# A change to a kernel

A Trainium2 kernel in Tile for eight cores. Each change is traced through the code before it is run; then its result is given, and at the end why.

## The inputs

From the reference program:

~~~python
D_MODEL = 1024
BATCH = 1
SEQ = 256
DEPTH = 1
GMLP_WIDTH = D_MODEL
GMLP_GROUPS = 4
GMLP_CHUNK = 128
N_HEADS = 8
HEAD_DIM = D_MODEL // N_HEADS
ATTN_WIDTH = N_HEADS * HEAD_DIM
MOBA_BLOCK = 256
MOBA_TOPK = 3
MOBA_QCHUNK = 16
N_EXPERTS = 32
TOP_K = 4
D_EXPERT = D_MODEL
SWIGLU_LIMIT = 7.0
SWIGLU_ALPHA = 1.702
MOE_BLOCK = 256
LN_EPS = 1e-5
DEEPNORM_ALPHA = (2 * DEPTH) ** 0.25
DEEPNORM_BETA = (8 * DEPTH) ** -0.25
IN_SPLITS = (GMLP_WIDTH, GMLP_WIDTH, ATTN_WIDTH, ATTN_WIDTH, ATTN_WIDTH, D_MODEL, D_MODEL)
IN_COLS = sum(IN_SPLITS)
kernel_name = "hybrid_gmlp_moba_moe_deepnorm"
_drawn_inputs = setup_float32
def setup_float32(seed: int = 0) -> dict:
    key = jax.random.key(0)
    ks = jax.random.split(key, 24)
    f32 = jnp.float32
    def nrm(k, shape, scale):
        return jax.random.normal(k, shape, f32) * scale
    D, L, E, F = D_MODEL, DEPTH, N_EXPERTS, D_EXPERT
    C, G = GMLP_CHUNK, GMLP_GROUPS
    return {
        "x": nrm(ks[0], (BATCH, SEQ, D), 1.0),
        "ln_in_g": 1.0 + nrm(ks[1], (D,), 0.02),
        "ln_in_b": nrm(ks[2], (D,), 0.02),
        "w_in": nrm(ks[3], (L, D, IN_COLS), D ** -0.5),
        "gmlp_ln_g": 1.0 + nrm(ks[4], (L, GMLP_WIDTH), 0.02),
        "gmlp_ln_b": nrm(ks[5], (L, GMLP_WIDTH), 0.02),
        "w_spatial": nrm(ks[6], (L, G, C, C), C ** -0.5),
        "b_spatial": 1.0 + nrm(ks[7], (L, G, C), 0.02),
        "w_branch_a": nrm(ks[8], (L, GMLP_WIDTH, D), GMLP_WIDTH ** -0.5),
        "w_branch_b": nrm(ks[9], (L, ATTN_WIDTH, D), ATTN_WIDTH ** -0.5),
        "w_out": nrm(ks[10], (L, D, D), DEEPNORM_BETA * D ** -0.5),
        "ln_mix_g": 1.0 + nrm(ks[11], (L, D), 0.02),
        "ln_mix_b": nrm(ks[12], (L, D), 0.02),
        "w_router": nrm(ks[13], (L, D, E), D ** -0.5),
        "b_router": nrm(ks[14], (L, E), 0.01),
        "w_up": nrm(ks[15], (L, E, D, 2 * F), D ** -0.5),
        "b_up": nrm(ks[16], (L, E, 2 * F), 0.01),
        "w_down": nrm(ks[17], (L, E, F, D), DEEPNORM_BETA * F ** -0.5),
        "b_down": nrm(ks[18], (L, E, D), 0.01),
        "ln_ffn_g": 1.0 + nrm(ks[19], (L, D), 0.02),
        "ln_ffn_b": nrm(ks[20], (L, D), 0.02),
    }
def setup_float32(seed=0):
    import zlib
    import numpy as np
    out = dict(_drawn_inputs(seed))
    spreads = {}
    factors = {'gmlp_ln_g': 74.075,
     'gmlp_ln_b': 79.767,
     'b_spatial': 58.538,
     'b_router': 3.477,
     'b_up': 8.0,
     'b_down': 8.0,
     'ln_ffn_g': 23.04,
     'ln_ffn_b': 23.807}
    for name, (base, spread) in spreads.items():
        noise = np.random.default_rng([zlib.crc32(name.encode()), seed]).standard_normal(out[name].shape)
        drawn = base * np.exp(spread * noise) if base else spread * noise
        out[name] = __import__('jax').numpy.asarray(drawn.astype(out[name].dtype))
    for name, factor in factors.items():
        out[name] = (out[name] * factor).astype(out[name].dtype)
    return out
def setup_inputs():
    return {k: jnp.asarray(v).astype(jnp.bfloat16) for k, v in setup_float32(0).items()}
~~~

## The kernel

This version passes the check below. Parts that the changes do not touch are left out, as marked.

~~~python
from concourse import mybir
import concourse.bass as bass
C8 = ("core_a", "core_b", "hbm")
C4 = ("core_a", "core_b")
GROUPS = [list(range(8))]
BF = mybir.dt.bfloat16
FH = mybir.dt.float16
F32 = mybir.dt.float32
I32 = mybir.dt.int32
ALU = mybir.AluOpType
ACTF = mybir.ActivationFunctionType
ET = mybir.EngineType
AX = mybir.AxisListType
EPS = 1e-5
ALPHA = 2.0 ** 0.25
YS = 1.0 / 64.0
DEPTH = 4
NWARM = 13
def input_shard_spec():
    return {
        "gmlp_ln_g": (None, C8),
        "gmlp_ln_b": (None, C8),
# ... lines 23 to 32 left out
    }
def kernel(tc, ins, outs):
    nc = tc.nc
    v, s, g, pe, sy = nc.vector, nc.scalar, nc.gpsimd, nc.tensor, nc.sync
    with (
        tc.sbuf_pool(name="wts", bufs=1) as wp,
        tc.sbuf_pool(name="keep", bufs=1) as kp,
        tc.sbuf_pool(name="work", bufs=2) as rp,
        tc.psum_pool(name="ps", bufs=1) as pp,
    ):
        _body(tc, nc, v, s, g, pe, sy, wp, kp, rp, pp, ins, outs)
def _body(tc, nc, v, s, g, pe, sy, wp, kp, rp, pp, ins, outs):
    KB = 1024
    def PA():
        return pp.tile([128, 512], F32, name="pa", tag="A", bufs=4)
    def PB(dt=F32):
        return pp.tile([128, 2048 // mybir.dt.size(dt)], dt, name="pb", tag="B", bufs=4)
    def K(shape, dt, name):
        return kp.tile(shape, dt, name=name)
    def nbytes(shape, dt):
        n = mybir.dt.size(dt)
        for d in shape[1:]:
            n *= d
        return (n + 31) // 32 * 32
    off = [144 * KB]
    off2 = [144 * KB]
    def EA(shape, dt, name):
        off[0] -= nbytes(shape, dt)
        assert off[0] >= 96 * KB, off[0]
        return wp.tile(shape, dt, name=name, offset=off[0])
    def EB(shape, dt, name):
        off2[0] -= nbytes(shape, dt)
        assert off2[0] >= 124 * KB, off2[0]
        return wp.tile(shape, dt, name=name, offset=off2[0])
# ... lines 67 to 71 left out
        sy.dma_start(out=xt[t][:], in_=x[t * 128:(t + 1) * 128, :])
    rows = EA([81, 128], BF, "rows")
    NT = 7
    win = EA([128, 8, 896], BF, "win")
    wv = ins["w_in"][0].rearrange("(k p) c -> p k c", p=128)
    for i in range(4):
        sy.dma_start(out=win[:, 2 * i:2 * i + 2, :], in_=wv[:, 2 * i:2 * i + 2, :])
    wb = EA([128, 8, 128], BF, "wb")
    xo = EA([128, 256], BF, "xo")
    def xo_load(t):
        sy.dma_start(
            out=xo[t * 64:(t + 1) * 64, :],
            in_=x[bass.ds(pid * 16 + t * 128, 16), :].rearrange("p (q c) -> q p c", q=4),
        )
    s.dma_start(out=rows[0:8, :], in_=ins["ln_in_g"][:].rearrange("(k c) -> k c", c=128))
    s.dma_start(out=rows[8:16, :], in_=ins["ln_in_b"][:].rearrange("(k c) -> k c", c=128))
    s.dma_start(out=rows[16:80, :], in_=ins["b_up"][0].rearrange("e (j c) -> (e j) c", c=128))
    s.dma_start(out=rows[80:81, :], in_=ins["gmlp_ln_g"][:, :])
    wsp = EA([128, 128], BF, "wsp")
    crow = EA([1, 256], BF, "crow")
    grow = EA([4, 6, 256], BF, "grow")
    wr = EA([128, 8, 32], BF, "wr")
    br = EA([1, 32], BF, "br")
    bd = K([4, 1024], BF, "bd")
    wa = EA([128, 8, 128], BF, "wa")
    wo = EA([128, 1024], BF, "wo")
    sy.dma_start(out=wb[:], in_=ins["w_branch_b"][0].rearrange("(p k) c -> p k c", k=8))
    s.dma_start(out=wr[:], in_=ins["w_router"][0].rearrange("(k p) e -> p k e", p=128))
    def grow_load(en, i):
        k = ("ln_in_g", "ln_in_b", "ln_mix_g", "ln_mix_b", "ln_ffn_g", "ln_ffn_b")[i]
        a = ins[k][:] if len(ins[k].shape) == 1 else ins[k][0]
        en.dma_start(out=grow[:, i, :], in_=a.rearrange("(q c) -> q c", q=4))
    sy.dma_start(out=wsp[:], in_=ins["w_spatial"][0, 0])
    sy.dma_start(out=wa[:], in_=ins["w_branch_a"][0].rearrange("(p k) c -> p k c", k=8))
    grow_load(sy, 4)
    sy.dma_start(out=wo[:], in_=ins["w_out"][0])
    grow_load(sy, 5)
    xo_load(0)
    xo_load(1)
    ident = K([128, 128], FH, "ident")
    v.memset(ident[:], 0.0)
    g.affine_select(out=ident[:], in_=ident[:], compare_op=ALU.not_equal, fill=1.0, base=0, pattern=[[-1, 128]], channel_multiplier=1)
    identb = K([128, 128], BF, "identb")
    v.tensor_copy(out=identb[:], in_=ident[:])
    mhalf = K([128, 2], F32, "mhalf")
    v.memset(mhalf[:], -0.5)
    junk = K([128, 1], F32, "junk")
    v.memset(junk[:], 0.0)
    s.activation(out=junk[:], in_=junk[:], func=ACTF.Gelu)
    mneg = K([128, 128], BF, "mneg")
    v.memset(mneg[:], 0.0)
    g.affine_select(out=mneg[:], in_=mneg[:], compare_op=ALU.is_ge, fill=1e30, base=0, pattern=[[-1, 128]], channel_multiplier=1)
    wz = wp.tile([128, 512], BF, name="wz", offset=0)
    v.memset(wz[:], 0.0)
    pw = PA()
    for _ in range(NWARM):
        pe.matmul(pw[:], lhsT=wz[:, 0:128], rhs=wz[:], start=True, stop=True)
    stream = []
    Wg, Wu, Wd = {}, {}, {}
    def pace():
        n = len(stream)
        if n > 1:
            tc.add_manual_dep(
                stream[-1].ins,
                stream[n - 2].ins.name,
                mybir.DependencyInfo(mybir.DependencyClass.NoSync, mybir.DependencyReason.DATA),
                reason="order",
            )
        if n > DEPTH:
            tc.add_manual_dep(
                stream[-1].ins,
                stream[n - 1 - DEPTH].ins.name,
                mybir.DependencyInfo(mybir.DependencyClass.Sync, mybir.DependencyReason.DATA),
                reason="pace",
            )
    def load_expert(e):
        base = (e % 3) * 48 * KB
        up = ins["w_up"][0, e].rearrange("(k p) (h c n) -> p k h c n", p=128, h=2, c=4)
        fine = e < 2
        for c in range(4):
            for h, W in ((0, Wg), (1, Wu)):
                t = wp.tile([128, 8, 256], BF, name=f"w{h}{e}_{c}", offset=base + (2 * c + h) * 4 * KB)
                W[e, c] = t
                for k in ((0, 4), (4, 8)) if fine else ((0, 8),):
                    stream.append(sy.dma_start(out=t[:, k[0]:k[1], :], in_=up[:, k[0]:k[1], h, c, :]))
                    pace()
        if e == 3:
            for hh in range(2):
                for i in range(2):
                    t = wp.tile([128, 4, 512], BF, name=f"wd{e}_{hh}{i}", offset=base + (32 + (2 * hh + i) * 4) * KB)
                    src = ins["w_down"][0, e, i * 512:(i + 1) * 512, hh * 512:(hh + 1) * 512].rearrange("(j p) n -> p j n", p=128)
                    for j in range(4):
                        Wd[e, 4 * i + j, hh] = t[:, j, :]
                    for j in ((0, 2), (2, 4)) if hh and i else ((0, 4),):
                        stream.append(sy.dma_start(out=t[:, j[0]:j[1], :], in_=src[:, j[0]:j[1], :]))
                        pace()
            return
        for i in range(4):
            t = wp.tile([128, 2, 1024], BF, name=f"wd{e}_{i}", offset=base + (32 + i * 4) * KB)
            for j in range(2):
                for hh in range(2):
                    Wd[e, 2 * i + j, hh] = t[:, j, hh * 512:(hh + 1) * 512]
            for j in ((0, 1), (1, 2)) if fine else ((0, 2),):
                stream.append(
                    sy.dma_start(
                        out=t[:, j[0]:j[1], :],
                        in_=ins["w_down"][0, e, i * 256 + j[0] * 128:i * 256 + j[1] * 128, :].rearrange("(j p) n -> p j n", p=128),
                    )
                )
                pace()
    st_m = K([128, 2, 2], F32, "st_m")
    st_r = K([128, 8, 4], F32, "st_r")
# ... lines 184 to 187 left out
    p_m = EB([128, 2, 1024], FH, "p_m")
    p_r = K([128, 2, 1024], FH, "p_r")
    h_m = K([128, 256], BF, "h_m")
    h_r = K([128, 2, 1024], BF, "h_r")
    G_m = K([32, 32], F32, "G_m")
    G_r = K([128, 2, 4], F32, "G_r")
    f_r = p_r
    o_m = K([128, 256], BF, "o_m")
    o_r = h_r
    shared = [st_r, ya_r, yb_r, p_r, h_r, G_r]
    with tc.collective(replica_groups=GROUPS, shared_outs=[t[:] for t in shared], sems=15) as cc:
        sems = list(cc.sems)
        def xchg(dst, src, i, src_ap=None, **kw):
            inc = cc.remote_dma_broadcast_einops(
                dst[:], src[:] if src_ap is None else src_ap, remote_sem=sems[i], **kw)
            cc.wait_inc(sems[i], inc, acquire=[dst[:]])
        cols = K([128, 81], F32, "cols")
        ptr = PB(BF)
        pe.transpose(ptr[:, 0:81], rows[:], identb[0:81, 0:81])
        v.tensor_copy(out=cols[:], in_=ptr[:, 0:81])
        for _ in range(4):
            pe.matmul(pw[:], lhsT=wz[:, 0:128], rhs=wz[:], start=True, stop=True)
        hT = EA([128, 8, 2, 128], FH, "hT")
        for t in range(2):
            bs = rp.tile([128, 2, 6], F32, name="bs")
            for i in range(2):
                v.bn_stats(out=bs[:, i, :], in_=xt[t][:, i * 512:(i + 1) * 512])
            mv = rp.tile([128, 2], F32, name="mv")
            v.bn_aggr(out=mv[:], in_=bs[:])
            rs = rp.tile([128, 1], F32, name="rs")
# ... lines 218 to 246 left out
        inc = cc.remote_dma_broadcast_einops(
            p_r[:].rearrange("p t (r f) -> p (t r) f", f=256), p_m[:].rearrange("p t (r f) -> p (t r) f", f=256),
            remote_sem=sems[14], rearrange="R p S f -> S p R f")
        cc.wait_inc(sems[14], inc, acquire=[p_r[:]])
        def blk(t):
            return rcv[:, bass.ds((t + (pid + (t + 1)) // 8) * 256, 256)]
# ... lines 253 to 261 left out
        for t in range(2):
            bs = rp.tile([128, 6], F32, name="bs1")
# ... lines 264 to 292 left out
        D = EB([128, 2, 128], FH, "D")
        for t in range(2):
            n = 128 * (t + 1)
            mn = rp.tile([128, 1], F32, name="mn")
            v.tensor_reduce(out=mn[:], in_=sc[t][:, 0:n], axis=AX.X, op=ALU.min)
            sm = rp.tile([128, 1], F32, name="sm")
# ... lines 299 to 324 left out
        s.copy(out=rsum[:], in_=p[0:1, 0:128])
# ... lines 326 to 339 left out
        v.tensor_tensor(out=v2[:], in0=mall[:, :, 0], in1=mall[:, :, 0], op=ALU.mult)
        v.tensor_tensor(out=v2[:], in0=v2[:], in1=mall[:, :, 1], op=ALU.subtract)
        v.tensor_scalar(out=v2[:], in0=v2[:], scalar1=-1.0, scalar2=EPS, op0=ALU.mult, op1=ALU.max)
        g.tensor_tensor(out=v2[:], in0=v2[:], in1=mhalf[:], op=ALU.pow)
        vn = EB([128, 2, 128], FH, "vn")
        p = PB()
        for t in range(2):
            v.tensor_scalar(out=vn[:, t, :], in0=va[:, t, :], scalar1=mall[:, t, 0:1], scalar2=v2[:, t:t + 1], op0=ALU.subtract, op1=ALU.mult)
            pe.matmul(p[:, t * 128:(t + 1) * 128], lhsT=vn[:, t, :], rhs=wT[:], start=True, stop=True)
        vs = EB([128, 256], F32, "vs")
        v.scalar_tensor_tensor(out=vs[:], in0=p[:, 0:256], scalar=cols[:, 80:81], in1=Rb[:].rearrange("p t c -> p (t c)"), op0=ALU.mult, op1=ALU.add)
        v.scalar_tensor_tensor(out=ya_m[:], in0=vs[:], scalar=YS, in1=uT[:], op0=ALU.mult, op1=ALU.mult)
        xchg(ya_r, ya_m, 1, repeat="R (c k) f -> S (R c) k f", sizes={"k": 8})
        identf = K([128, 128], F32, "identf")
        v.tensor_copy(out=identf[:], in_=ident[:])
        b0 = K([128, 32], FH, "b0")
        b1 = K([128, 32], FH, "b1")
        v.memset(b0[:], 0.0)
        v.memset(b1[:], 0.0)
        b0f = K([128, 16], F32, "b0f")
        v.tensor_reduce(out=b0f[:], in_=identf[:].rearrange("p (r q) -> p q r", r=8), axis=AX.X, op=ALU.add)
        v.tensor_copy(out=b0[:, 0:16], in_=b0f[:])
        v.tensor_copy(out=b1[:, 16:32], in_=b0[:, 0:16])
        bq = K([128, 2, 4, 16], F32, "bq")
        for t in range(2):
            v.tensor_reduce(
                out=bq[:, t, 0, :], in_=identf[:, t * 64:(t + 1) * 64].rearrange("k (q p) -> k p q", q=4),
                axis=AX.X, op=ALU.add)
        v.tensor_scalar(out=bq[:, :, 0, :], in0=bq[:, :, 0, :], scalar1=0.25, scalar2=None, op0=ALU.mult)
        for q in range(1, 4):
# ... lines 370 to 372 left out
        bs4 = bsel[:].rearrange("k (t q p) -> k t q p", t=2, q=4)
        g.affine_select(out=bs4, in_=bs4, compare_op=ALU.is_equal, fill=0.0, base=0, pattern=[[0, 2], [1, 4], [0, 16]], channel_multiplier=-1)
        epsr = K([1, 2], F32, "epsr")
        v.memset(epsr[:, 0:1], 0.0)
        v.memset(epsr[:, 1:2], EPS)
        gains = K([128, 6, 256], BF, "gains")
        for i in range(3):
            p = PB()
            pe.matmul(p[:], lhsT=bsel[:], rhs=grow[:, 2 * i:2 * i + 2, :].rearrange("q i c -> q (i c)"), start=True, stop=True)
            s.copy(out=gains[:, 2 * i:2 * i + 2, :].rearrange("q i c -> q (i c)"), in_=p[:])
        bqs = K([128, 128], F32, "bqs")
        v.tensor_scalar(out=bqs[:], in0=bq[:].rearrange("k t q p -> k (t q p)"), scalar1=1.0 / 256.0, scalar2=None, op0=ALU.mult)
        def ln_own(src, sq, gi, out):
            xs = rp.tile([128, 256], FH, name="xs", bufs=1)
            v.scalar_tensor_tensor(out=xs[:], in0=src, scalar=1.0, in1=src, op0=ALU.mult, op1=ALU.mult, accum_out=sq[:, 1:2])
            p = PB()
            pe.matmul(p[:, 0:2], lhsT=onef[:], rhs=epsr[:], start=True, stop=False)
            pe.matmul(p[:, 0:2], lhsT=bqs[:], rhs=sq[:], start=False, stop=True)
            m2 = rp.tile([128, 1], F32, name="m2")
            v.tensor_scalar(out=m2[:], in0=p[:, 0:1], scalar1=p[:, 0:1], scalar2=-1.0, op0=ALU.mult, op1=ALU.mult)
            rs = rp.tile([128, 1], F32, name="rso")
            v.tensor_scalar(out=rs[:], in0=m2[:], scalar1=p[:, 1:2], scalar2=EPS, op0=ALU.add, op1=ALU.max)
            g.tensor_tensor(out=rs[:], in0=rs[:], in1=mhalf[:, 0:1], op=ALU.pow)
            xn = rp.tile([128, 256], F32, name="xn", bufs=1)
            v.scalar_tensor_tensor(out=xn[:], in0=src, scalar=p[:, 0:1], in1=gains[:, 2 * gi, :], op0=ALU.subtract, op1=ALU.mult)
            v.scalar_tensor_tensor(out=out, in0=xn[:], scalar=rs[:], in1=gains[:, 2 * gi + 1, :], op0=ALU.mult, op1=ALU.add)
        sq0 = K([128, 2], F32, "sq0")
        v.tensor_reduce(out=sq0[:, 0:1], in_=xo[:], axis=AX.X, op=ALU.add)
        h0 = K([128, 256], F32, "h0")
        ln_own(xo[:], sq0, 0, h0[:])
        v.tensor_scalar(out=h0[:], in0=h0[:], scalar1=ALPHA, scalar2=None, op0=ALU.mult)
        wrf = EB([128, 8, 32], F32, "wrf")
        v.tensor_copy(out=wrf[:], in_=wr[:])
        brf = K([1, 32], F32, "brf")
        v.tensor_copy(out=brf[:], in_=br[:])
# ... lines 408 to 417 left out
        v.tensor_tensor(out=ma[:], in0=pa_[:, 0:256], in1=gts[0][:], op=ALU.mult)
        v.tensor_tensor(out=mT[:], in0=ma[:], in1=mb[:], op=ALU.add)
        for t in range(2):
            for hh in range(2):
                p = PA()
                pe.matmul(p[:], lhsT=mT[:, t * 128:(t + 1) * 128], rhs=wo[:, hh * 512:(hh + 1) * 512], start=True, stop=True)
                o = p_m[:, t, hh * 512:(hh + 1) * 512]
                if hh == 0:
                    v.tensor_copy(out=o, in_=p[:])
                else:
                    s.copy(out=o, in_=p[:])
        xchg(p_r, p_m, 3, rearrange="R (S p) t n -> S (R p) t n")
        def fold(src, parts=((0, 0), (0, 1), (1, 0), (1, 1)), p=None):
            p = PB() if p is None else p
            for t, a in parts:
                j = t * 2 + a
                for h_, bm in ((0, b0), (1, b1)):
                    q = 2 * a + h_
                    pe.matmul(p[32 * j:32 * j + 32, 0:256], lhsT=bm[:], rhs=src[:, t, q * 256:(q + 1) * 256], start=(h_ == 0), stop=(h_ == 1))
            return p
        p = fold(p_r)
        h1 = K([128, 256], F32, "h1")
        sq1 = K([128, 2], F32, "sq1")
        v.scalar_tensor_tensor(out=h1[:], in0=p[:, 0:256], scalar=1.0 / YS, in1=h0[:], op0=ALU.mult, op1=ALU.add, accum_out=sq1[:, 0:1])
        h2 = K([128, 256], F32, "h2")
        ln_own(h1[:], sq1, 1, h2[:])
        s.copy(out=h_m[:], in_=h2[:])
        inc = cc.remote_dma_broadcast_einops(
            h_r[:], h_m[:], remote_sem=sems[4], repeat="R (t q p) c -> S (R p) t (q c)", sizes={"t": 2, "q": 4})
        cc.wait_inc(sems[4], inc, acquire=[h_r[:]])
        p = PB()
        for i in range(2):
            pe.transpose(p[:, i * 128:(i + 1) * 128], h2[:, i * 128:(i + 1) * 128], identf[:])
        h2T = EB([128, 2, 4, 32], F32, "h2T")
        for i in range(2):
            (v.tensor_copy if i == 0 else s.copy)(
                out=h2T[:, i].rearrange("c q (t p) -> c t q p", t=2),
                in_=p[:, i * 128:(i + 1) * 128].rearrange("c (t q p) -> c t q p", t=2, q=4),
            )
        p = PB()
        for i in range(2):
            for q in range(4):
                pe.matmul(p[0:32, 0:32], lhsT=h2T[:, i, q, :], rhs=wrf[:, q * 2 + i, :], start=(q == 0 and i == 0), stop=False)
        pe.matmul(p[0:32, 0:32], lhsT=onef[0:1, 0:32], rhs=brf[:], start=False, stop=True)
        pw2 = PA()
        for _ in range(7):
            pe.matmul(pw2[:], lhsT=identb[:], rhs=h_r[:, 0, 0:512], start=True, stop=True)
        lg = K([32, 32], F32, "lg")
        v.tensor_copy(out=lg[:], in_=p[0:32, 0:32])
        t8 = K([32, 8], F32, "t8")
        v.max(out=t8[:], in_=lg[:])
        nm = K([32, 1], F32, "nm")
        v.tensor_scalar(out=nm[:], in0=t8[:, 0:1], scalar1=-1.0, scalar2=None, op0=ALU.mult)
        eg = K([32, 32], F32, "eg")
        s.activation(out=eg[:], in_=lg[:], func=ACTF.Exp, bias=nm[:])
        gsum = K([32, 1], F32, "gsum")
        v.scalar_tensor_tensor(out=eg[:], in0=lg[:], scalar=t8[:, 3:4], in1=eg[:], op0=ALU.is_ge, op1=ALU.mult, accum_out=gsum[:])
        v.reciprocal(out=gsum[:], in_=gsum[:])
        v.tensor_scalar(out=G_m[:], in0=eg[:], scalar1=gsum[:], scalar2=None, op0=ALU.mult)
        inc = cc.remote_dma_broadcast_einops(
            G_r[:], G_m[:], remote_sem=sems[5], rearrange="R (t p) (S e) -> S (R p) t e", sizes={"t": 2, "S": 8})
        cc.wait_inc(sems[5], inc, acquire=[G_r[:]])
        s.activation(out=junk[0:32, :], in_=eg[:, 0:1], func=ACTF.Silu)
        v.tensor_scalar(out=h2[:], in0=h2[:], scalar1=ALPHA, scalar2=None, op0=ALU.mult)
# ... lines 482 to 497 left out
        ST = K([128, 2, 3, 256], FH, "ST")
        Dg = K([128, 2, 2, 128], FH, "Dg")
        A = K([128, 8, 320], FH, "actT")
        v.memset(A[:, :, 256:320], 0.0)
        ye0 = K([128, 512], BF, "ye0")
        ye = K([128, 2, 1024], BF, "ye")
        GG = [K([128, 2, 256], FH, f"gg{i}") for i in range(2)]
        RL = [K([128, 2, 256], FH, f"rl{i}") for i in range(2)]
        SG = [K([128, 2, 256], FH, f"sg{i}") for i in range(2)]
# ... lines 507 to 526 left out
        S = K([128, 4, 2, 384], BF, "S")
        def build_S(e):
            for t in range(2):
                v.tensor_scalar(out=S[:, e, t, :], in0=iota1[:], scalar1=pos[:, t, e:e + 1], scalar2=None, op0=ALU.is_equal)
        with tc.manual_schedule(engines={ET.PE, ET.Activation, ET.DVE, ET.Pool}):
            R1 = {}
            ENG = (("pe", pe, ET.PE), ("s", s, ET.Activation), ("v", v, ET.DVE))
            vals = []
            def load_regs():
                _, n = nc.values_load_multi_w_load_instructions(
                    ci[0:1, :], engines=[x_[2] for x_ in ENG], min_val=1, max_val=512,
                    skip_runtime_bounds_check_because="the counts are clamped to 32..256 tokens and the widths are 1 or 512 by construction")
                vals.extend(n)
            def regs(e):
                for nm_, en, _et in ENG:
                    n = vals[e]
                    R1[nm_, "n", e] = en.shape_register(e)
                    en.move_shape([R1[nm_, "n", e]], [[(1, n)]])
                    if nm_ != "pe":
                        R1[nm_, "x", e] = en.shape_register(8 + e)
                        en.move_shape([R1[nm_, "x", e]], [[(1, n), (256, 2)]])
            def regs2(e):
                for b in (1, 2):
                    for nm_, en, _et in ENG:
                        R1[nm_, b, e] = en.shape_register(16 + 2 * e + b - 1)
                        en.move_shape([R1[nm_, b, e]], [[(1, vals[4 * b + e])]])
            def dyn(ap, who, kind, e):
                return ap.shape_from_register(R1[who, kind, e])
            def gather(e):
                for kk in range(4):
                    p = PB()
                    for k2 in range(2):
                        k = kk * 2 + k2
                        for t in range(2):
                            pe.matmul(
                                dyn(p[:, k2 * 256:(k2 + 1) * 256], "pe", "n", e), lhsT=h_r[:, t, k * 128:(k + 1) * 128],
                                rhs=dyn(S[:, e, t, 64:320], "pe", "n", e), start=(t == 0), stop=(t == 1))
                    o = XeT[e % 2][:, 2 * kk:2 * kk + 2, :]
                    i = p[:].rearrange("p (k n) -> p k n", k=2)
                    if kk % 2 == 0:
                        v.tensor_copy(out=dyn(o, "v", "x", e), in_=dyn(i, "v", "x", e))
                    else:
                        s.activation(out=dyn(o, "s", "x", e), in_=dyn(i, "s", "x", e), func=ACTF.Copy)
            def diag(e):
                for t in range(2):
                    v.tensor_scalar(out=Dg[:, e % 2, t, :], in0=ident[:], scalar1=Gs[:, t, e:e + 1], scalar2=None, op0=ALU.mult)
            def slots(e):
                p, q = PB(), PB()
                for t in range(2):
                    cs = slice(t * 128, (t + 1) * 128)
                    for o, lt in (
                        (p[:, cs], S[:, e, t, 0:128]),
                        (q[:, cs], S[:, e, t, 128:256]),
                        (q[:, 256 + t * 128:256 + (t + 1) * 128], S[:, e, t, 256:384]),
                    ):
                        pe.matmul(o, lhsT=lt, rhs=Dg[:, e % 2, t, :], start=True, stop=True)
                v.tensor_copy(out=ST[:, e % 2, 0, :], in_=p[:, 0:256])
                s.copy(out=ST[:, e % 2, 1:3, :].rearrange("p b n -> p (b n)"), in_=q[:])
            def fill(p, n):
                for _ in range(n):
                    pe.matmul(p[:], lhsT=identb[:], rhs=S[:, 0].rearrange("p t n -> p (t n)")[:, 0:512], start=True, stop=True, skip_group_check=True)
            def up(e):
                pend = None
                def finish(c):
                    i = c % 2
                    v.tensor_scalar(out=dyn(RL[i][:], "v", "x", e), in0=dyn(RL[i][:], "v", "x", e), scalar1=14.0, scalar2=-6.0, op0=ALU.min, op1=ALU.add)
                    v.tensor_tensor(out=A[:, 2 * c:2 * c + 2, 0:256], in0=SG[i][:], in1=RL[i][:], op=ALU.mult)
                for c in range(4):
# ... lines 595 to 626 left out
                    if c == 2:
                        if e < 3:
                            gather(e + 1)
                        else:
                            combine(e - 1)
                            slots(e)
                    if pend is not None:
                        finish(pend)
                    pend = c
                finish(pend)
            def more(e, p, b, j, hh):
                pe.matmul(
                    dyn(p[:], "pe", b, e), lhsT=A[:, j, 128 * b - 64:128 * b + 64],
                    rhs=dyn(Wd[e, j, hh], "pe", b, e), start=(j == 0), stop=(j == 7))
            def down(e):
                for b, hh in ((1, 0), (1, 1), (2, 0), (2, 1)):
                    p = PB()
                    for j in range(8):
                        more(e, p, b, j, hh)
                    o, i = ye[:, b - 1, hh * 512:(hh + 1) * 512], p[:]
                    if hh == 0:
                        v.tensor_copy(out=dyn(o, "v", b, e), in_=dyn(i, "v", b, e))
                    else:
                        s.activation(out=dyn(o, "s", b, e), in_=dyn(i, "s", b, e), func=ACTF.Copy)
                p0 = PB()
                for j in range(8):
                    for hh in range(2):
                        pe.matmul(p0[64 * hh:64 * hh + 64, :], lhsT=A[:, j, 0:64], rhs=Wd[e, j, hh], start=(j == 0), stop=(j == 7))
                v.tensor_copy(out=ye0[:], in_=p0[:])
            f_m = [[wp.tile([128, 512], FH, name=f"f_m{t}{hh}", offset=(48 + 2 * t + hh) * KB) for hh in range(2)] for t in range(2)]
            def send_half(hh):
                for t in range(2):
                    if t:
                        s.copy(out=f_m[t][hh][:], in_=Y[t][hh][:])
                    else:
                        v.tensor_copy(out=f_m[t][hh][:], in_=Y[t][hh][:])
                for t in (1, 0):
                    o = f_r[:, t, hh * 512:(hh + 1) * 512]
                    inc = cc.remote_dma_broadcast_einops(
                        o, f_m[t][hh][:], remote_sem=sems[6 + 2 * t + hh], rearrange="R (S p) n -> S (R p) n")
                    cc.wait_inc(sems[6 + 2 * t + hh], inc, acquire=[o])
            ye1 = wp.tile([128, 512], BF, name="ye1", offset=52 * KB)
            def group(ps, q, js, hh, last=False):
                def rare():
                    for j in js:
                        for b in (1, 2):
                            more(3, q[b - 1], b, j, hh)
                if not last:
                    rare()
                w = 512 // len(ps)
                for j in js:
                    r = 64 * (j % 2)
                    for i, p in enumerate(ps):
                        pe.matmul(
                            p[r:r + 64, 0:w], lhsT=A[:, j, 0:64], rhs=Wd[3, j, hh][:, i * w:(i + 1) * w],
                            start=(j < 2), stop=(j >= 6))
                if last:
                    rare()
            def rare_out(q, hh):
                for b in (1, 2):
                    v.tensor_copy(
                        out=dyn(ye[:, b - 1, hh * 512:(hh + 1) * 512], "v", b, 3), in_=dyn(q[b - 1][:], "v", b, 3))
            def combine_half(src, hh):
                for t in range(2):
                    pe.matmul(
                        Y[t][hh][:], lhsT=ST[:, 1, 0, t * 128:(t + 1) * 128], rhs=src[:],
                        start=False, stop=False, skip_group_check=True)
                    rest(3, t, hh)
                send_half(hh)
            def down_last():
                F, p = PB(), PB()
                q = [PB() for _ in range(2)]
                group([p], q, (0, 1, 2, 3), 0)
                fill(F, 2)
                group([p], q, (4, 5, 6, 7), 0)
                fill(F, 2)
                s.copy(out=ye0[:], in_=p[:])
                rare_out(q, 0)
                ps = [PB() for _ in range(2)]
                q = [PB() for _ in range(2)]
                group(ps, q, (0, 1, 2, 3), 1)
                combine_half(ye0, 0)
                group(ps, q, (4, 5), 1)
                group(ps, q, (6, 7), 1, last=True)
                s.copy(out=ye1[:, 0:256], in_=ps[0][:, 0:256])
                v.tensor_copy(out=ye1[:, 256:512], in_=ps[1][:, 0:256])
                rare_out(q, 1)
                combine_half(ye1, 1)
            def rest(e, t, hh):
                for b in (1, 2):
                    pe.matmul(
                        dyn(Y[t][hh][:], "pe", b, e), lhsT=ST[:, e % 2, b, t * 128:(t + 1) * 128],
                        rhs=dyn(ye[:, b - 1, hh * 512:(hh + 1) * 512], "pe", b, e),
                        start=False, stop=(e == 3 and b == 2), skip_group_check=True)
            def combine(e):
                for t in range(2):
                    for hh in range(2):
                        pe.matmul(
                            Y[t][hh][:], lhsT=ST[64 * hh:64 * hh + 64, e % 2, 0, t * 128:(t + 1) * 128],
                            rhs=ye0[64 * hh:64 * hh + 64, :], start=False, stop=False, skip_group_check=True)
                    for hh in range(2):
                        rest(e, t, hh)
            build_S(0)
            load_regs()
# ... lines 731 to 735 left out
            Y = [[PA() for _ in range(2)] for _ in range(2)]
            GT = K([4, 256], FH, "GT")
            def gates():
                p = PB(FH)
                for t in range(2):
                    pe.transpose(p[0:4, t * 128:(t + 1) * 128], G16[:, t, :], ident[:])
                s.copy(out=GT[:], in_=p[0:4, 0:256])
            for e in range(4):
                up(e)
                if e == 0:
                    for t in range(2):
                        for hh in range(2):
                            pe.matmul(Y[t][hh][:], lhsT=GT[:, t * 128:(t + 1) * 128], rhs=bd[:, hh * 512:(hh + 1) * 512], start=True, stop=False, skip_group_check=True)
                if 0 < e < 3:
                    combine(e - 1)
                if 0 < e < 3:
                    slots(e)
                if e < 3:
                    diag(e + 1)
                    down(e)
            down_last()
            pf = PB()
            for hh in range(2):
                if hh:
                    fill(PB(), 3)
                for t in (1, 0):
                    fold(f_r, ((t, hh),), pf)
        sq2 = K([128, 2], F32, "sq2")
        v.scalar_tensor_tensor(out=h1[:], in0=pf[:, 0:256], scalar=1.0, in1=h2[:], op0=ALU.mult, op1=ALU.add, accum_out=sq2[:, 0:1])
        ln_own(h1[:], sq2, 2, o_m[:])
        for t in range(2):
            for hh in range(2):
                o = o_r[:, t, hh * 512:(hh + 1) * 512]
                j = t * 64 + hh * 32
                inc = cc.remote_dma_broadcast_einops(
                    o, o_m[j:j + 32, :], remote_sem=sems[10 + 2 * t + hh],
                    repeat="R (q p) c -> S (R p) (q c)", sizes={"q": 2})
                cc.wait_inc(sems[10 + 2 * t + hh], inc, acquire=[o])
    for t in range(2):
        for hh in range(2):
            cs = slice(hh * 512, (hh + 1) * 512)
            sy.dma_start(out=outs[0][0, t * 128:(t + 1) * 128, cs], in_=o_r[:, t, cs])
~~~

## The check

Each version is built for the chip and then run in the instruction-level simulator with its race detector on. The run must end, and the outputs must be finite and agree with the reference within bounds. A version can fail by a data race, a semaphore race, a deadlock, NaN or inf, wrong values, a read of memory that it has not written, or a refusal by the build. The simulator fills memory that was never written with NaN and refuses most reads of bytes that still belong to an earlier tile. Tile gives a tile its slot at its first write; tiles of one tag take their slots in the order in which the code first writes them, while other ready work may be reordered; a deadlock over slots is found when the kernel is built.

## Change 1, to the kernel above

~~~diff
--- before.py
+++ after.py
@@ -96,7 +96,7 @@
     wa = EA([128, 8, 128], BF, "wa")
     wo = EA([128, 1024], BF, "wo")
     sy.dma_start(out=wb[:], in_=ins["w_branch_b"][0].rearrange("(p k) c -> p k c", k=8))
-    s.dma_start(out=wr[:], in_=ins["w_router"][0].rearrange("(k p) e -> p k e", p=128))
+    s.dma_start(out=wr[:].rearrange("c (q i) e -> c q i e", q=4), in_=ins["w_router"][0].rearrange("(q c i) e -> c q i e", q=4, i=2))
     def grow_load(en, i):
         k = ("ln_in_g", "ln_in_b", "ln_mix_g", "ln_mix_b", "ln_ffn_g", "ln_ffn_b")[i]
         a = ins[k][:] if len(ins[k].shape) == 1 else ins[k][0]
@@ -156,15 +156,14 @@
                     stream.append(sy.dma_start(out=t[:, k[0]:k[1], :], in_=up[:, k[0]:k[1], h, c, :]))
                     pace()
         if e == 3:
-            for hh in range(2):
-                for i in range(2):
-                    t = wp.tile([128, 4, 512], BF, name=f"wd{e}_{hh}{i}", offset=base + (32 + (2 * hh + i) * 4) * KB)
-                    src = ins["w_down"][0, e, i * 512:(i + 1) * 512, hh * 512:(hh + 1) * 512].rearrange("(j p) n -> p j n", p=128)
-                    for j in range(4):
-                        Wd[e, 4 * i + j, hh] = t[:, j, :]
-                    for j in ((0, 2), (2, 4)) if hh and i else ((0, 4),):
-                        stream.append(sy.dma_start(out=t[:, j[0]:j[1], :], in_=src[:, j[0]:j[1], :]))
-                        pace()
+            for q in range(4):
+                t = wp.tile([128, 8, 256], BF, name=f"wd{e}_{q}", offset=base + (32 + q * 4) * KB)
+                src = ins["w_down"][0, e, :, q * 256:(q + 1) * 256].rearrange("(j p) n -> p j n", p=128)
+                for j in range(8):
+                    Wd[e, j, q] = t[:, j, :]
+                for j in ((0, 4), (4, 8)) if q == 3 else ((0, 8),):
+                    stream.append(sy.dma_start(out=t[:, j[0]:j[1], :], in_=src[:, j[0]:j[1], :]))
+                    pace()
             return
         for i in range(4):
             t = wp.tile([128, 2, 1024], BF, name=f"wd{e}_{i}", offset=base + (32 + i * 4) * KB)
@@ -360,6 +359,10 @@
         v.tensor_reduce(out=b0f[:], in_=identf[:].rearrange("p (r q) -> p q r", r=8), axis=AX.X, op=ALU.add)
         v.tensor_copy(out=b0[:, 0:16], in_=b0f[:])
         v.tensor_copy(out=b1[:, 16:32], in_=b0[:, 0:16])
+        b0s = K([128, 32], FH, "b0s")
+        b1s = K([128, 32], FH, "b1s")
+        v.tensor_scalar(out=b0s[:], in0=b0[:], scalar1=1.0 / YS, scalar2=None, op0=ALU.mult)
+        v.tensor_scalar(out=b1s[:], in0=b1[:], scalar1=1.0 / YS, scalar2=None, op0=ALU.mult)
         bq = K([128, 2, 4, 16], F32, "bq")
         for t in range(2):
             v.tensor_reduce(
@@ -384,20 +387,19 @@
         v.tensor_scalar(out=bqs[:], in0=bq[:].rearrange("k t q p -> k (t q p)"), scalar1=1.0 / 256.0, scalar2=None, op0=ALU.mult)
         def ln_own(src, sq, gi, out):
             xs = rp.tile([128, 256], FH, name="xs", bufs=1)
-            v.scalar_tensor_tensor(out=xs[:], in0=src, scalar=1.0, in1=src, op0=ALU.mult, op1=ALU.mult, accum_out=sq[:, 1:2])
+            v.tensor_reduce(out=sq[:, 0:1], in_=src, axis=AX.X, op=ALU.add)
+            s.activation(out=xs[:], in_=src, func=ACTF.Square, accum_out=sq[:, 1:2])
             p = PB()
             pe.matmul(p[:, 0:2], lhsT=onef[:], rhs=epsr[:], start=True, stop=False)
             pe.matmul(p[:, 0:2], lhsT=bqs[:], rhs=sq[:], start=False, stop=True)
             m2 = rp.tile([128, 1], F32, name="m2")
-            v.tensor_scalar(out=m2[:], in0=p[:, 0:1], scalar1=p[:, 0:1], scalar2=-1.0, op0=ALU.mult, op1=ALU.mult)
+            v.tensor_scalar(out=m2[:], in0=p[:, 0:1], scalar1=p[:, 0:1], scalar2=p[:, 1:2], op0=ALU.mult, op1=ALU.subtract)
             rs = rp.tile([128, 1], F32, name="rso")
-            v.tensor_scalar(out=rs[:], in0=m2[:], scalar1=p[:, 1:2], scalar2=EPS, op0=ALU.add, op1=ALU.max)
-            g.tensor_tensor(out=rs[:], in0=rs[:], in1=mhalf[:, 0:1], op=ALU.pow)
+            g.tensor_scalar(out=rs[:], in0=m2[:], scalar1=EPS, scalar2=-0.5, op0=ALU.abs_max, op1=ALU.pow)
             xn = rp.tile([128, 256], F32, name="xn", bufs=1)
             v.scalar_tensor_tensor(out=xn[:], in0=src, scalar=p[:, 0:1], in1=gains[:, 2 * gi, :], op0=ALU.subtract, op1=ALU.mult)
             v.scalar_tensor_tensor(out=out, in0=xn[:], scalar=rs[:], in1=gains[:, 2 * gi + 1, :], op0=ALU.mult, op1=ALU.add)
         sq0 = K([128, 2], F32, "sq0")
-        v.tensor_reduce(out=sq0[:, 0:1], in_=xo[:], axis=AX.X, op=ALU.add)
         h0 = K([128, 256], F32, "h0")
         ln_own(xo[:], sq0, 0, h0[:])
         v.tensor_scalar(out=h0[:], in0=h0[:], scalar1=ALPHA, scalar2=None, op0=ALU.mult)
@@ -427,27 +429,26 @@
                 else:
                     s.copy(out=o, in_=p[:])
         xchg(p_r, p_m, 3, rearrange="R (S p) t n -> S (R p) t n")
-        def fold(src, parts=((0, 0), (0, 1), (1, 0), (1, 1)), p=None):
-            p = PB() if p is None else p
-            for t, a in parts:
-                j = t * 2 + a
-                for h_, bm in ((0, b0), (1, b1)):
-                    q = 2 * a + h_
-                    pe.matmul(p[32 * j:32 * j + 32, 0:256], lhsT=bm[:], rhs=src[:, t, q * 256:(q + 1) * 256], start=(h_ == 0), stop=(h_ == 1))
-            return p
-        p = fold(p_r)
-        h1 = K([128, 256], F32, "h1")
+        def residual(p, src):
+            pe.matmul(p[:, 0:256], lhsT=identf[:], rhs=src, start=True, stop=False, skip_group_check=True)
+        def fold(p, src, q, bms):
+            for t in range(2):
+                j = t * 2 + q // 2
+                pe.matmul(p[32 * j:32 * j + 32, 0:256], lhsT=bms[q % 2][:], rhs=src(t, q), start=False, stop=(q % 2 == 1), skip_group_check=True)
+        p = PB()
+        residual(p, h0[:])
+        for q in range(4):
+            fold(p, lambda t, q: p_r[:, t, q * 256:(q + 1) * 256], q, (b0s, b1s))
         sq1 = K([128, 2], F32, "sq1")
-        v.scalar_tensor_tensor(out=h1[:], in0=p[:, 0:256], scalar=1.0 / YS, in1=h0[:], op0=ALU.mult, op1=ALU.add, accum_out=sq1[:, 0:1])
         h2 = K([128, 256], F32, "h2")
-        ln_own(h1[:], sq1, 1, h2[:])
+        ln_own(p[:, 0:256], sq1, 1, h2[:])
         s.copy(out=h_m[:], in_=h2[:])
         inc = cc.remote_dma_broadcast_einops(
             h_r[:], h_m[:], remote_sem=sems[4], repeat="R (t q p) c -> S (R p) t (q c)", sizes={"t": 2, "q": 4})
         cc.wait_inc(sems[4], inc, acquire=[h_r[:]])
         p = PB()
         for i in range(2):
-            pe.transpose(p[:, i * 128:(i + 1) * 128], h2[:, i * 128:(i + 1) * 128], identf[:])
+            pe.transpose(p[:, i * 128:(i + 1) * 128], h2[:].rearrange("p (c i) -> p i c", i=2)[:, i, :], identf[:])
         h2T = EB([128, 2, 4, 32], F32, "h2T")
         for i in range(2):
             (v.tensor_copy if i == 0 else s.copy)(
@@ -549,7 +550,8 @@
                 for b in (1, 2):
                     for nm_, en, _et in ENG:
                         R1[nm_, b, e] = en.shape_register(16 + 2 * e + b - 1)
-                        en.move_shape([R1[nm_, b, e]], [[(1, vals[4 * b + e])]])
+                        n = vals[4 * b + e] if e < 3 else (vals[4 * b + e] + 1) // 2
+                        en.move_shape([R1[nm_, b, e]], [[(1, n)]])
             def dyn(ap, who, kind, e):
                 return ap.shape_from_register(R1[who, kind, e])
             def gather(e):
@@ -653,65 +655,58 @@
                     for hh in range(2):
                         pe.matmul(p0[64 * hh:64 * hh + 64, :], lhsT=A[:, j, 0:64], rhs=Wd[e, j, hh], start=(j == 0), stop=(j == 7))
                 v.tensor_copy(out=ye0[:], in_=p0[:])
-            f_m = [[wp.tile([128, 512], FH, name=f"f_m{t}{hh}", offset=(48 + 2 * t + hh) * KB) for hh in range(2)] for t in range(2)]
-            def send_half(hh):
-                for t in range(2):
-                    if t:
-                        s.copy(out=f_m[t][hh][:], in_=Y[t][hh][:])
-                    else:
-                        v.tensor_copy(out=f_m[t][hh][:], in_=Y[t][hh][:])
-                for t in (1, 0):
-                    o = f_r[:, t, hh * 512:(hh + 1) * 512]
-                    inc = cc.remote_dma_broadcast_einops(
-                        o, f_m[t][hh][:], remote_sem=sems[6 + 2 * t + hh], rearrange="R (S p) n -> S (R p) n")
-                    cc.wait_inc(sems[6 + 2 * t + hh], inc, acquire=[o])
-            ye1 = wp.tile([128, 512], BF, name="ye1", offset=52 * KB)
-            def group(ps, q, js, hh, last=False):
-                def rare():
-                    for j in js:
-                        for b in (1, 2):
-                            more(3, q[b - 1], b, j, hh)
-                if not last:
-                    rare()
-                w = 512 // len(ps)
+            f_m = [wp.tile([128, 2, 256], FH, name=f"f_m{q}", offset=(48 + q) * KB) for q in range(4)]
+            yq = [wp.tile([128, 256], BF, name=f"yq{q}", offset=52 * KB + q * 512) for q in range(4)]
+            f_f = f_r[:].rearrange("p t n -> p (t n)")
+            def f_q(q):
+                return f_f[:, q * 512:(q + 1) * 512].rearrange("p (t n) -> p t n", t=2)
+            def group(p, js, q):
                 for j in js:
                     r = 64 * (j % 2)
-                    for i, p in enumerate(ps):
+                    pe.matmul(p[r:r + 64, 0:256], lhsT=A[:, j, 0:64], rhs=Wd[3, j, q], start=(j < 2), stop=(j >= 6))
+            def rare(p, q):
+                for b in (1, 2):
+                    for j in range(8):
                         pe.matmul(
-                            p[r:r + 64, 0:w], lhsT=A[:, j, 0:64], rhs=Wd[3, j, hh][:, i * w:(i + 1) * w],
-                            start=(j < 2), stop=(j >= 6))
-                if last:
-                    rare()
-            def rare_out(q, hh):
+                            dyn(p[:, (b - 1) * 256:b * 256], "pe", b, 3), lhsT=A[:, j, 128 * b - 64:128 * b + 64],
+                            rhs=dyn(Wd[3, j, q], "pe", b, 3), start=(j == 0), stop=(j == 7))
+            def rare_out(p, q):
                 for b in (1, 2):
                     v.tensor_copy(
-                        out=dyn(ye[:, b - 1, hh * 512:(hh + 1) * 512], "v", b, 3), in_=dyn(q[b - 1][:], "v", b, 3))
-            def combine_half(src, hh):
+                        out=dyn(ye[:, b - 1, q * 256:(q + 1) * 256], "v", b, 3), in_=dyn(p[:, (b - 1) * 256:b * 256], "v", b, 3))
+            def combine_q(q):
+                hh, c = q // 2, (q % 2) * 256
                 for t in range(2):
                     pe.matmul(
-                        Y[t][hh][:], lhsT=ST[:, 1, 0, t * 128:(t + 1) * 128], rhs=src[:],
+                        Y[t][hh][:, c:c + 256], lhsT=ST[:, 1, 0, t * 128:(t + 1) * 128], rhs=yq[q][:],
                         start=False, stop=False, skip_group_check=True)
-                    rest(3, t, hh)
-                send_half(hh)
+                    for b in (1, 2):
+                        pe.matmul(
+                            dyn(Y[t][hh][:, c:c + 256], "pe", b, 3), lhsT=ST[:, 1, b, t * 128:(t + 1) * 128],
+                            rhs=dyn(ye[:, b - 1, q * 256:(q + 1) * 256], "pe", b, 3),
+                            start=False, stop=(b == 2), skip_group_check=True)
+                v.tensor_copy(out=f_m[q][:, 0, :], in_=Y[0][hh][:, c:c + 256])
+                s.copy(out=f_m[q][:, 1, :], in_=Y[1][hh][:, c:c + 256])
+                inc = cc.remote_dma_broadcast_einops(
+                    f_q(q), f_m[q][:], remote_sem=sems[6 + q], rearrange="R (S p) t n -> S (R p) t n")
+                cc.wait_inc(sems[6 + q], inc, acquire=[f_q(q)])
             def down_last():
-                F, p = PB(), PB()
-                q = [PB() for _ in range(2)]
-                group([p], q, (0, 1, 2, 3), 0)
-                fill(F, 2)
-                group([p], q, (4, 5, 6, 7), 0)
-                fill(F, 2)
-                s.copy(out=ye0[:], in_=p[:])
-                rare_out(q, 0)
-                ps = [PB() for _ in range(2)]
-                q = [PB() for _ in range(2)]
-                group(ps, q, (0, 1, 2, 3), 1)
-                combine_half(ye0, 0)
-                group(ps, q, (4, 5), 1)
-                group(ps, q, (6, 7), 1, last=True)
-                s.copy(out=ye1[:, 0:256], in_=ps[0][:, 0:256])
-                v.tensor_copy(out=ye1[:, 256:512], in_=ps[1][:, 0:256])
-                rare_out(q, 1)
-                combine_half(ye1, 1)
+                for q in range(4):
+                    p, r = PB(), PB()
+                    if q < 3:
+                        rare(r, q)
+                        group(p, range(8), q)
+                        if q:
+                            combine_q(q - 1)
+                    else:
+                        group(p, range(4), q)
+                        combine_q(q - 1)
+                        group(p, range(4, 8), q)
+                        rare(r, q)
+                    s.copy(out=yq[q][:, 0:128], in_=p[:, 0:128])
+                    v.tensor_copy(out=yq[q][:, 128:256], in_=p[:, 128:256])
+                    rare_out(r, q)
+                combine_q(3)
             def rest(e, t, hh):
                 for b in (1, 2):
                     pe.matmul(
@@ -755,14 +750,13 @@
                     down(e)
             down_last()
             pf = PB()
-            for hh in range(2):
-                if hh:
+            residual(pf, h2[:])
+            for q in range(4):
+                if q == 3:
                     fill(PB(), 3)
-                for t in (1, 0):
-                    fold(f_r, ((t, hh),), pf)
+                fold(pf, lambda t, q: f_q(q)[:, t, :], q, (b0, b1))
         sq2 = K([128, 2], F32, "sq2")
-        v.scalar_tensor_tensor(out=h1[:], in0=pf[:, 0:256], scalar=1.0, in1=h2[:], op0=ALU.mult, op1=ALU.add, accum_out=sq2[:, 0:1])
-        ln_own(h1[:], sq2, 2, o_m[:])
+        ln_own(pf[:, 0:256], sq2, 2, o_m[:])
         for t in range(2):
             for hh in range(2):
                 o = o_r[:, t, hh * 512:(hh + 1) * 512]
~~~

### Trace

1. The diff, hunk by hunk.
 - `wr` load: channel order in `wr[c, 2q+i, e]`.
 - `load_expert(3)`: four `[128, 8, 256]` tiles, keys `Wd[3, j, q]`.
 - `b0s`, `b1s`: two small fp16 tiles.
 - `ln_own`: sum by `tensor_reduce`, squares on ScalarE, new variance algebra, `pow` in a `g.tensor_scalar`.
 - `residual`/`fold`: the residual enters PSUM by an fp32 matmul, and `h1` goes away.
 - Router transpose: stride-2 input.
 - `regs2`: expert 3 widths halved.
 - `down_last`: quarters, new `f_m`, `yq`, `f_q`, sems 6..9, tag B tiles.
 - Tail: `residual(pf, h2[:])`, four folds, `ln_own(pf...)`.

2. Router. Does the new `wr` order match the transpose? The load puts row `256q + 2c + i` at partition c, index `2q+i`. The transpose takes `h2` column `2c+i` into PSUM partition c, for token row (t, q, p). `h2T[c, i, q, (t p)]` meets `wrf[:, q*2+i, :]`. Take q=3, i=1, c=127: channel 768+254+1 = 1023 on both sides. For q=0, i=0, c=0 it is channel 0. Each source run (i, e) is 64 contiguous elements, and the SBUF side keeps partitions in dim 0. They agree.

3. Expert 3 weights. Each tile is 8*256*2 = 4096 B at 32, 36, 40, 44 KiB, ending at 48 KiB. `Wd[3, j, q]` holds rows j*128.. and columns q*256... There are five DMAs (1+1+1+2), as many as the old 1+1+1+2, so the pacing list keeps its length. Does a printed reader still use the old half key? `down` and `more` run for e<3 only, and `rare` and `group` index by q. None does.

4. Variance. `bqs` carries 1/256 times 0.25, so p0 is the mean, and p1 is the mean square plus EPS from `epsr`. Now `m2 = p0*p0 - p1 = -(var+EPS)`. `abs_max` with EPS gives var+EPS, and `pow` -0.5 gives the positive reciprocal root. Without the absolute value a negative base would give NaN; `op0=ALU.abs_max` closes that. `m2` and `rs` are in SBUF, so GpSimd touches no PSUM. `pow` already runs on GpSimd as a tensor_tensor; for the tensor_scalar form the Trainium skill does not say, a small residual risk.

5. Operands of `ln_own` with a PSUM `src`. `tensor_reduce` and the ScalarE Square read PSUM, which both engines may. The `xn` instruction has in0 in PSUM, its scalar in PSUM as a pointer, and `gains` in SBUF: one PSUM tensor input. The PSUM page of the Trainium skill says pointer scalars do not count, which also covers `m2` with two pointer scalars. Is sq fully written? Column 0 by the reduce, column 1 by `accum_out`, both before the `bqs` matmul; `sq0` is also filled inside now. The reduce and the Square read one bank from two engines, a collision if simultaneous; Tile serialises two engines on the same bank within a tensor, so they are ordered. Fp16 `xs` had the same squares stored before and is never read; the accumulator is fp32.

6. Residual in PSUM. `residual` is start=True over 128 partitions and columns 0:256, so all four quadrants get their bits set on those columns. Fold for q=0 writes quadrants j=0 and 2, q=1 the same, q=2 and 3 write j=1 and 3, all start=False. Each therefore adds, and no start follows to clear anything. Scale: `b0s` holds 64 exactly in fp16, matching the old `1.0 / YS`. The tail uses `b0, b1` with scale 1.0 as before. `h0` is multiplied by ALPHA before `residual`; `h2` is scaled before the manual block. `identf` is fp32 like its rhs. Whether unseen lines name `h1` cannot be told from the print.

7. Widths. `vals` for b=1,2 are 1 or 512. (512+1)//2 = 256 and (1+1)//2 = 1, so neither becomes 0 nor exceeds the 256-column views. Register floor division already occurs with `pid`. Every printed user of `R1[.., b, 3]` works on a quarter: `rare`, `rare_out`, `combine_q`. With width 1, `ye` column q*256 is written by `rare_out(r, q)` and just that column is read by `combine_q(q)`, so no unwritten column is met.

8. PSUM groups in `down_last`. In `r`, b=1 fills columns 0:256 through j=7, then b=2's start clears the bank's bits; group one is finished and only bits are cleared, so its data stand. In `p`, j=0 starts rows 0-63 and j=1 rows 64-127, in different quadrants; j=6 and 7 stop them. For q=3 the split at j=4 keeps `start=(j < 2)` false. `Y` was started over 512 columns by the GT matmul; quarter q=0 adds to columns 0:256, q=1 to 256:512 with start=False, even after a stop flag. The skill says that flag has no observable effect, so q=1 still accumulates.

9. Could the slots deadlock? Tag B has 4 buffers. q=0 takes p0,r0; q=1 takes p1,r1; q=2 needs the first pair, released by `s.copy`, `v.tensor_copy` and `rare_out(r, 0)`, all written before `combine_q(0)` work on those engines. In q=3 the PE does group half, `combine_q(2)`, group half; its inputs `yq[2]` and `ye` come from copies placed earlier on both engines. `pf` then takes a freed slot, with `PB()` for fill and one for statistics. No cycle appears.

10. SBUF reuse. `f_m[q]` is 2*256*2 = 1024 B at 48..52 KiB; `yq[q]` is 512 B each, 52..54 KiB. Both lie in expert 1's first two up tiles, last read in `up(1)`; expert 3 occupies 0..48 KiB. Tile orders the overlap. Both halves of `yq[q]` (0:128 ScalarE, 128:256 VectorE) are written before `combine_q(q)`. While `v.tensor_copy` reads `Y[0]`, `s.copy` reads `Y[1]`, another bank. The next quarter's matmul into a bank being read is ordered by the same-bank rule.

11. Exchange. `f_q(q)` is 512 contiguous fp16 elements, q=3 ending at 2048, exactly `p_r`. Source and destination are `[128, 2, 256]`, and sems are 6, 7, 8, 9, one send each, distinct from 10..14. Could a peer still read `p_r` for the first fold? Its `h_m` follows that fold, and expert work here needs `h_r` from every peer, so that read is over. Fold q reads `f_q(q)[:, t, :]`, token half t, channels q*256.., into row 32*(2t+q//2), with 16 rows chosen by `bms[q % 2]`: the (t, q, p) order of `h2`.

12. Weighing. No fault follows from the printed lines. The riskiest access is the dynamic quarter-width read of `ye` and write of `Y`; `n = vals[...] if e < 3 else (vals[...] + 1) // 2` closes it. Remaining doubt lies in the builder's acceptance of the GpSimd form and in hidden lines. A pass is expected.

Verdict before the run: it passes the check (chance of passing: 82 in 100).

### Result

The version was refused by the build.

~~~text
AssertionError: tensor_scalar on nc.gpsimd: op0=abs_max and op1=pow must each be one of bypass, add, subtract, mult, max, min, is_equal, is_gt, is_ge, is_le, is_lt, the Pool engine's TENSOR_SCALAR op set (neuron-cc: NCC_IXCG966 "Instruction engine check failed (Pool)"; a bit-vector op pair is a Vector-engine-only form there, NCC_IBIR766). not_equal and the bit-vector ops run on nc.vector.tensor_scalar; divide, pow, mod and abs_max on neither engine's tensor_scalar
~~~

## Trying a fix

The message refuses `g.tensor_scalar` with op0=abs_max and op1=pow: neither is in the Pool engine's TENSOR_SCALAR set, and it adds that abs_max and pow run on neither engine's tensor_scalar. The only printed line with that pair is the `rs` line of `ln_own`, which the change put in place of an add/max on VectorE and a GpSimd `tensor_tensor` pow; the first call of `ln_own` is enough to stop the build. Step 4 left this form as a doubt. The new `m2` is p0*p0 - p1 = -(var + EPS), so a repair must flip its sign, keep the base at EPS or more, and raise it to -0.5 in an accepted form. The `v2` lines already do that: mult by -1.0, max with EPS, then `tensor_tensor` pow against `mhalf`. No other printed tensor_scalar uses either op.

~~~diff
--- before.py
+++ after.py
@@ -396,5 +396,6 @@
             v.tensor_scalar(out=m2[:], in0=p[:, 0:1], scalar1=p[:, 0:1], scalar2=p[:, 1:2], op0=ALU.mult, op1=ALU.subtract)
             rs = rp.tile([128, 1], F32, name="rso")
-            g.tensor_scalar(out=rs[:], in0=m2[:], scalar1=EPS, scalar2=-0.5, op0=ALU.abs_max, op1=ALU.pow)
+            v.tensor_scalar(out=rs[:], in0=m2[:], scalar1=-1.0, scalar2=EPS, op0=ALU.mult, op1=ALU.max)
+            g.tensor_tensor(out=rs[:], in0=rs[:], in1=mhalf[:, 0:1], op=ALU.pow)
             xn = rp.tile([128, 256], F32, name="xn", bufs=1)
             v.scalar_tensor_tensor(out=xn[:], in0=src, scalar=p[:, 0:1], in1=gains[:, 2 * gi, :], op0=ALU.subtract, op1=ALU.mult)
~~~

Both patched forms stand in the passing kernel at `v2`, and the values are the intended 1/sqrt(var + EPS), with a positive base. `m2`, `rs` and `mhalf` are in SBUF, so GpSimd reads no PSUM, and no tile, semaphore or space is added. The build stopped early, so the quarter-width code of `down_last`, the register division and the PSUM residual are still untested; they are the main risk, though the recount of slots, columns and semaphores finds no fault. Chance of passing: 84 in 100.

The patched version passed the check.

The run confirms that the build accepts the patched version and that it passes the check; it was not run on a chip. The patch cures the fault for the check: `m2` still carries the negated variance, and the base is clamped before the power. It gives up the single GpSimd instruction that was to do both clamp and power, so `ln_own` is back at three small steps. The quarters and the PSUM residual passed together with it, none tested alone.

## Why change 1 failed

The deciding rule comes from the build's message: both ops of a GpSimd tensor_scalar have to belong to that instruction's own set, so either of the two ops alone would be refused, and a move to VectorE's tensor_scalar would not help. Before the change, `ln_own` clamped with `max` on VectorE and kept `pow` in a `g.tensor_tensor` whose exponent came from `mhalf`, a form the build accepts.

On a chip. The build refuses this version, so no program exists and nothing reaches a chip.

The trace in hindsight. Step 4 went wrong. It took up the right instruction and worked out its arithmetic, then let its legality pass as "a small residual risk" because "`pow` already runs on GpSimd as a tensor_tensor". That carried an op from one instruction to another, and it treated `abs_max` only as the guard against NaN, without asking whether the instruction takes it. The printed code gave a hint: the removed line keeps `pow` in a `g.tensor_tensor` with the tile `mhalf` built for the exponent, and the `v2` line for the spatial branch does the same. No printed tensor_scalar of the kernel before the change uses `pow` or `abs_max`. That pattern does not prove the rule, but it called for more than a small discount.

Step 12 repeated the doubt and still named the `ye` and `Y` accesses the riskiest; the patched version passed with those accesses unchanged.

To carry over. When a change moves an ALU op such as `pow` or `abs_max` into a tensor_scalar, check both of its ops against the set that this instruction has on its engine; an op's use in another instruction on the same engine does not show that it is allowed there.
